# A change to a kernel

A Trainium2 kernel in raw Bass. Each change is traced through the code before it is run; then its result is given, and at the end why.

## The inputs

From the reference program:

~~~python
D_MODEL = 1024
BATCH = 1
SEQ = 256
DEPTH = 2
N_MIXERS = 2
N_MLA_LAYERS = (DEPTH + 1) // 2
N_SB_LAYERS = DEPTH // 2
BLOCK_Q = 128
EPS = 1e-6
MLA_HEADS = 8
MLA_Q_LORA = 384
MLA_KV_LORA = 256
MLA_NOPE = 128
MLA_ROPE = 64
MLA_V = 128
ROPE_THETA = 10000.0
POS_OFFSET_MAX = 4096
SB_HEADS = 8
SB_HEAD_DIM = D_MODEL // SB_HEADS
MEM_LEN = 256
MEM_HEADS = 4
MEM_HEAD_DIM = 128
D_FF = 4 * D_MODEL
NEG_BIG = -1e30
N_A_LAYERS = DEPTH // 2
N_B_LAYERS = DEPTH - N_A_LAYERS
ALPHA = (2.0 * DEPTH) ** 0.25
BETA = (8.0 * DEPTH) ** -0.25
LN_EPS = 1e-5
NEG_INF = -1e30
RET_HEADS = 4
RET_QK_DIM = D_MODEL // RET_HEADS
RET_V_DIM = 2 * D_MODEL // RET_HEADS
RET_CHUNK = 128
RET_IN = 2 * RET_HEADS * RET_QK_DIM + 2 * RET_HEADS * RET_V_DIM
NSA_HEADS = 16
NSA_GROUPS = 4
NSA_REP = NSA_HEADS // NSA_GROUPS
NSA_HEAD_DIM = D_MODEL // NSA_HEADS
N_BRANCH = 3
CMP_STRIDE = 16
CMP_LEN = 2 * CMP_STRIDE
CMP_HIDDEN = 256
SLC_BLOCK = 64
SLC_TOPK = 16
WINDOW = 512
Q_BLOCK = 128
def setup_inputs(seed=0):
    out = dict(first_inputs(seed))
    for name, value in second_inputs(seed + 1).items():
        if name != "x":
            out[name + "_2"] = value
    return out
def setup_inputs(seed=0):
    import zlib
    import numpy as np
    out = dict(_drawn_inputs(seed))
    spreads = {}
    factors = {'norm_mix': 3.725,
     'norm_cross': 8.0,
     'norm_mem': 7.554,
     'mla_g_q': 8.0,
     'mla_g_kv': 5.909,
     'ada_b_2': 3.32,
     'kv_ada_b_2': 29.213,
     'cmp_pe_2': 8.0,
     'cmp_b1_2': 62.566}
    for name, (base, spread) in spreads.items():
        noise = np.random.default_rng([zlib.crc32(name.encode()), seed]).standard_normal(out[name].shape)
        drawn = base * np.exp(spread * noise) if base else spread * noise
        out[name] = jnp.asarray(drawn.astype(out[name].dtype))
    for name, factor in factors.items():
        out[name] = (out[name] * factor).astype(out[name].dtype)
    return out
~~~

## The kernel

This version passes the check below. Parts that the changes do not touch are left out, as marked.

~~~python
import concourse.bass as bass
import numpy as np
from concourse import mybir
from contextlib import ExitStack
F32 = mybir.dt.float32
F32R = mybir.dt.float32r
I32 = mybir.dt.int32
U32 = mybir.dt.uint32
ALU = mybir.AluOpType
ACT = mybir.ActivationFunctionType
AX_X = mybir.AxisListType.X
P = 128
D = 1024
C = D // P
T = 256
TB = T // P
MEM = 256
D_FF = 4 * D
FF = D_FF // P
# ... lines 20 to 24 left out
NSA_H, NSA_G, NSA_D = 16, 4, 64
CMP_STRIDE, CMP_LEN, CMP_HID = 16, 32, 256
N_CMP = T // CMP_STRIDE - 1
PEER_H, N_KEYS, TOPK = 8, 128, 16
HC = PEER_H * 2
ROPE_THETA = 10000.0
EPS, LN_EPS = 1e-6, 1e-5
ALPHA = float((2.0 * DEPTH) ** 0.25)
MASKED = -1e30
LOWEST = -3.0e38
VECTOR_COLUMNS = [
    (0, "norm_mix"), (16, "norm_cross"), (32, "norm_mem"), (48, "norm_mlp"), (64, "norm_final"),
    (72, "mla_g_q"), (75, "mla_g_kv"), (128, "ln_g_2"), (160, "ln_b_2"), (192, "kv_ada_b_2"),
# ... lines 38 to 44 stand in the diff
    start, n = {}, 0
    for name, count in (("setup", 0), ("mla", 24), ("cross0", 6), ("mlp0", 16), ("sb", 12),
                        ("cross1", 6), ("mlp1", 16), ("retention", 24), ("groups", 12), ("route0", 18),
                        ("weigh0", T // 4), ("shared", 11), ("nsa", 5), ("route1", 18), ("weigh1", T // 4)):
        start[name] = n
        n += count
    return start
UNITS = first_units()
# ... lines 53 to 61 left out
PEER_TILES = [2 * 2 * FF + 16 + C + 32 + 2 * C + 16]
PEER_TILES.append(PEER_TILES[0] + 2 * P + 16)
def shape_constants():
    f = np.float32
    part = np.arange(P)
    eye = np.eye(P, dtype=f)
    iota = np.broadcast_to(np.arange(P, dtype=f), (P, P))
    q = part[:, None, None] + P * np.arange(TB)[None, :, None]
# ... lines 70 to 77 left out
    inv_col = inv_freq[(part % ROPE) % (ROPE // 2)][:, None]
    eps = np.stack([np.full(P, EPS, f), np.full(P, LN_EPS, f)], axis=1)
    keep = np.concatenate([eye, iota, np.ones((P, P), f), np.zeros((P, P), f), causal,
# ... lines 81 to 104 left out
class Count:
    def __init__(self):
        self.n = 0
    def up(self, k=1):
        self.n += k
        return self.n
def build(nc, I, out):
    with ExitStack() as ctx:
        def sb(name, shape, dt=F32):
            return ctx.enter_context(nc.sbuf_tensor(name, shape, dt))
        def sem(name):
            return ctx.enter_context(nc.semaphore(name))
        hT = sb("hT", [P, C, T])
        with ExitStack() as first_life:
            ring = first_life.enter_context(nc.sbuf_tensor("ring", [P, RING, PANEL], F32))
            xn = first_life.enter_context(nc.sbuf_tensor("xn", [P, C, T], F32))
            hot_rows = first_life.enter_context(nc.sbuf_tensor("hot_rows", [P, C, T], F32))
        tile_ring = sb("tile_ring", [P, RING, D])
        w_high = sb("w_high", [P, 2, D], F32R)
        w_low = sb("w_low", [P, 2, D], F32R)
        x_high = sb("x_high", [P, C, T], F32R)
        x_low = sb("x_low", [P, C, T], F32R)
        keep = sb("keep", [P, I["keep_const"].shape[1]])
        vecs = sb("vecs", [P, 3 * P])
        peT = sb("peT", [P, 2, CMP_LEN])
        mods = sb("mods", [P, MODS + 3 * C])
        shifts = mods[:, MODS:]
        cmp_w2 = sb("cmp_w2", [P, 2, 2, NSA_D])
        cmp_w2k = sb("cmp_w2k", [P, 2, 2, NSA_D])
        route = sb("route", [P, TB, 3, P])
# ... lines 135 to 141 stand in the diff
        ps = ctx.enter_context(nc.psum_tensor("ps", [P, 8, 512], F32))
        at = 0
        def const(n):
            nonlocal at
            at += n
            return keep[:, at - n:at]
        ident, iota, ones, zeros = const(P), const(P), const(P), const(P)
        causal = const(TB * T)
# ... lines 150 to 158 left out
        def region(start):
            pos = [start]
            def take(*dims):
                n = int(np.prod(dims))
                ap = arena[:, pos[0]:pos[0] + n]
                pos[0] += n
                assert pos[0] <= P * T
                if len(dims) == 2:
                    ap = ap.rearrange("p (a b) -> p a b", b=dims[1])
                if len(dims) == 3:
                    ap = ap.rearrange("p (a b c) -> p a b c", b=dims[1], c=dims[2])
                return ap
            take.pos = pos
            return take
# ... lines 173 to 223 left out
        score = [mem(HC, N_KEYS) for _ in range(TB)]
        comb = mem(PEER_H, TOPK * TOPK)
        equal = mem(PEER_H * TOPK, TOPK)
        top_v = mem(HC, TOPK)
        top_u = mem(HC, TOPK).bitcast(U32)
        top_i = mem(HC, TOPK)
        pick_v = mem(PEER_H, TOPK)
        pick_u = mem(PEER_H, TOPK).bitcast(U32)
        half_u = mem(2, PEER_H * TOPK).bitcast(U32)
        half_f = mem(2, PEER_H * TOPK)
        hot_row = hot_rows[:, :, :].rearrange("p a b -> p (a b)").rearrange("p (b t n) -> p b t n", b=2, n=P)
        hot_col = xn[:, :, :].rearrange("p a b -> p (a b)").rearrange("p (b t n) -> p b t n", b=2, n=P)
# ... lines 236 to 242 left out
        unit_done = sem("unit_done")
        unit_taken = sem("unit_taken")
        operand_ready = sem("operand_ready")
        dve_step = sem("dve_step")
        act_step = sem("act_step")
# ... lines 248 to 276 left out
        tile_used = sem("tile_used")
        keys_loaded = sem("keys_loaded")
        sums_open = sem("sums_open")
        high_ready = sem("high_ready")
        low_ready = sem("low_ready")
        row_high = sem("row_high")
        act_sums = sem("act_sums")
        gate_stored = sem("gate_stored")
# ... lines 285 to 292 stand in the diff
        def turned(b):
            return ps[:, (6, 3)[b % 2], :]
        def bank(u):
            return ps[:, u % BANKS, :]
        def bank2(u, n=T):
            return ps[:, u % BANKS, 0:2 * n].rearrange("p (a t) -> p a t", t=n)
        block = ctx.enter_context(nc.Block())
        @block.sync
        def _(sp):
            units = Count()
            bare = Count()
            issued = Count()
            freed = [None] * RING
            def panels(count, issue, free):
                n0 = issued.n
                issued.up(count)
                looped = count >= 2 * RING and count % RING == 0
                for i in range(RING if looped else count):
                    s = (n0 + i) % RING
# ... lines 312 to 315 left out
                if looped:
                    with sp.Fori(1, count // RING) as j:
                        for s in range(RING):
                            sp.wait_ge(*free((j - 1) * RING + s))
                            issue(j * RING + s, (n0 + s) % RING)
                    for i in range(count - RING, count):
                        freed[(n0 + i) % RING] = free(i)
            def by_unit(per_panel=1):
                u0 = units.n
                return lambda i: (unit_done, i * per_panel + (u0 + per_panel))
# ... lines 326 to 328 left out
            def columns(w, count, width=256, chunks=C):
                v = w.rearrange("(c p) n -> p c n", p=P)
                def issue(i, s):
                    sp.dma_start(ring[:, s, 0:chunks * width].rearrange("p (c n) -> p c n", n=width),
                                 v[:, :, bass.ds(i * width, width)]).then_inc(loaded[s], 16)
                panels(count, issue, by_unit())
                units.up(count)
            split, tile_freed = Count(), [None] * RING
# ... lines 337 to 342 left out
            def stream_tiles(count, issue, free=None):
                n0 = split.n
# ... lines 345 to 355 left out
            def row_tiles(w, count, free=None):
                v = w.rearrange("(i p) d -> i p d", p=P)
                stream_tiles(count, lambda i, s: sp.dma_start(tile_ring[:, s, :], v[i]).then_inc(tile_loaded[s], 16), free)
            def column_tiles(w, n_units, col=0):
                v = w.rearrange("(c p) n -> p c n", p=P)
                def issue(i, s):
                    sp.dma_start(tile_ring[:, s, :].rearrange("p (c n) -> p c n", n=P),
                                 v[:, :, bass.ds(i * P + col, P)]).then_inc(tile_loaded[s], 16)
# ... lines 364 to 426 left out
            def peer(l):
                column_tiles(I["peer_w_q_2"][l], 8)
                sp.wait_ge(unit_done, units.n - 7)
# ... lines 430 to 457 left out
            sp.wait_ge(unit_done, units.n - 7)
            sp.dma_start(b1_row, I["cmp_b1_2"].unsqueeze(0)).then_inc(b1_loaded, 16)
# ... lines 460 to 466 left out
            def issue_q(i, s):
                src = w_in[:, :, 512 * (i // 2):512 * (i // 2) + 512].rearrange("p c (e n) -> p c e n", e=2)
                dst = ring[:, s, :].rearrange("p (c r e d) -> p c r e d", r=2, e=2, d=NSA_D)
                for r in range(2):
                    for e in range(2):
                        col = P * (i % 2) + NSA_D * r
                        sp.dma_start(dst[:, :, r, e, :], src[:, :, e, col:col + NSA_D]).then_inc(loaded[s], 16)
# ... lines 474 to 494 left out
        def _(pool):
# ... lines 496 to 498 left out
                pool.dma_start(mod_tiles[:, s, :], v[i]).then_inc(mod_loaded[s], 16)
            for s in range(RING):
                load(s, s)
            with pool.Fori(1, MODS // RING) as j:
                for s in range(RING):
                    pool.wait_ge(mod_used, j * RING + (s + 1 - RING))
                    load(j * RING + s, s)
            pool.wait_ge(mod_used, MODS)
# ... lines 507 to 518 stand in the diff
            panels = Count()
            items, outs, hidden = Count(), Count(), Count()
            split = Count()
            def slot_ready(dmas=1):
                s = panels.n % RING
                panels.up()
                loads[s] += dmas
                pe.wait_ge(loaded[s], 16 * loads[s])
                return s
            def open_unit():
                u = units.n
                units.up()
                if u >= BANKS:
                    pe.wait_ge(unit_taken, u - BANKS + 1)
                return u
            def all_taken():
                pe.wait_ge(unit_taken, units.n)
            def wait_operand():
                pe.wait_ge(operand_ready, operands.up())
            def stream(count, body):
                if count >= 2 * RING and count % RING == 0:
                    s0, u0 = panels.n, units.n
                    with pe.Fori(0, count // RING) as j:
                        for k in range(RING):
                            s = (s0 + k) % RING
                            pe.wait_ge(loaded[s], j * 16 + 16 * (loads[s] + 1))
                            pe.wait_ge(unit_taken, j * RING + (u0 + k - BANKS + 1))
                            body(s, u0 + k).then_inc(unit_done, 1)
# ... lines 547 to 550 left out
                else:
                    for _ in range(count):
                        s = slot_ready()
                        u = open_unit()
                        body(s, u).then_inc(unit_done, 1)
            def feature_major(src, chunks=C):
# ... lines 557 to 587 left out
            def out_rows(count, src, dmas=1):
# ... lines 589 to 597 left out
                if count >= 2 * RING:
                    s0 = panels.n
# ... lines 600 to 614 left out
            def split_columns(count):
                n0, u0 = split.n, units.n
                with pe.Fori(0, count // BANKS) as j:
                    for k in range(2 * BANKS):
                        q, a = k // 2, k % 2
                        if a == 0:
                            pe.wait_ge(unit_taken, j * BANKS + (u0 + q - BANKS + 1))
                        pe.wait_ge(low_ready, j * (2 * BANKS) + (n0 + k + 1))
# ... lines 623 to 625 left out
                        mm.then_inc((tile_used, unit_done)[a], 1)
                split.up(2 * count)
                units.up(count)
            def split_rows(src, count):
                open_sums(src)
                n0 = split.n
                with pe.Fori(0, count // RING) as j:
                    for k in range(RING):
                        pe.wait_ge(low_ready, j * RING + (n0 + k + 1))
# ... lines 635 to 688 left out
            for i in range(3):
# ... lines 690 to 698 left out
                mm.then_inc(unit_done, 1)
            squares([range(QC), range(QC, QC + KVC)])
            wait_operand()
            for i in range(4):
# ... lines 703 to 709 left out
                mm.then_inc(unit_done, 1)
# ... lines 711 to 714 left out
                mm.then_inc(unit_done, 1)
            squares([range(C, 2 * C)])
            for i in range(2):
                s = slot_ready()
                w = ring[:, s, :].rearrange("p (c h n) -> p c h n", c=KVC, h=4)
                for pair in range(2):
# ... lines 721 to 725 left out
                    mm.then_inc(unit_done, 1)
                for b in range(TB):
# ... lines 728 to 731 left out
                    mm.then_inc(unit_done, 1)
# ... lines 733 to 735 left out
            nc.tensor.matmul(bank(u)[:, T:2 * T], rot_twice[0:ROPE, :], kpe[0:ROPE, :], start=True, stop=True).then_inc(unit_done, 1)
            for i in range(4):
                u = open_unit()
                nc.tensor.matmul(bank(u)[:, 0:T], rot, qpe[:, i, :], start=True, stop=True).then_inc(unit_done, 1)
# ... lines 740 to 752 left out
            def cross_and_mlp(l):
# ... lines 754 to 764 left out
                def weigh(h, pT, dst):
# ... lines 766 to 808 left out
            def peer(l):
# ... lines 810 to 813 left out
                for b in range(TB):
                    for i in range(4):
                        u = open_unit()
                        for k in range(4):
                            n = 4 * i + k
                            mm = nc.tensor.matmul(bank(u)[:, k * P:(k + 1) * P], pqT[:, n, b * P:(b + 1) * P],
                                                  keysT[:, n, :], start=True, stop=True)
                        mm.then_inc(unit_done, 1)
                all_taken()
                t0, n0 = l * P, split.n
                def tiles(j, begun=True):
                    for k in range(RING):
                        a = k % 2
                        pe.wait_ge(low_ready, j * RING + (n0 + k + 1))
                        if begun or k >= 2:
                            pe.wait_ge(gate_stored, j * RING + (t0 + k - 1))
                        for c in range(C):
                            mm = products(ps[:, 4 + a, 0:T], slice(c * P, (c + 1) * P), a, c, c == 0, c == C - 1)
                        mm.then_inc(act_sums, 1)
                tiles(0, begun=l > 0)
                with pe.Fori(1, P // RING) as j:
                    tiles(j)
                split.up(P)
                wait_operand()
                for b in range(TB):
                    u = open_unit()
                    for k in range(3):
                        mm = nc.tensor.transpose(bank(u)[:, k * P:(k + 1) * P], route[:, b, k, :], ident)
                    mm.then_inc(unit_done, 1)
                u0 = units.n
                assert u0 == UNITS[f"weigh{l}"]
# ... lines 845 to 851 stand in the diff
                            for t in range(4):
                                mm = nc.tensor.matmul(bank(u)[:, t * P:(t + 1) * P], hot_col[:, b, 4 * q + t, :],
                                                      hot_row[:, b, 4 * q + t, :], start=True, stop=True)
                            mm.then_inc(unit_done, 1)
                units.up(T // 4)
                all_taken()
                split_rows(gates, P)
            wait_operand()
# ... lines 860 to 863 left out
            for h in range(RET_H):
                u = open_unit()
                for kb in range(2):
                    for c in range(2):
                        n = 2 * h + c
                        mm = nc.tensor.matmul(bank(u)[:, kb * T:(kb + 1) * T - kb * P], KT[:, n, kb * P:(kb + 1) * P],
                                              QT[:, n, kb * P:T], start=c == 0, stop=c == 1)
                mm.then_inc(unit_done, 1)
                all_taken()
                for e2 in range(2):
                    u = open_unit()
                    for e in range(2):
                        col = h * RET_DV + (2 * e2 + e) * P
                        nc.tensor.matmul(bank(u)[:, e * T:(e + 1) * T], VR[:, 0, col:col + P], probT[:, 0, 0:T],
                                         start=True, stop=True)
                        mm = nc.tensor.matmul(bank(u)[:, e * T + P:(e + 1) * T], VR[:, 1, col:col + P], probT[:, 0, T:T + P],
                                              start=False, stop=True, skip_group_check=True)
                    mm.then_inc(unit_done, 1)
# ... lines 882 to 894 left out
            for c in range(2):
                for pair in range(2):
# ... lines 897 to 903 left out
                    mm.then_inc(unit_done, 1)
# ... lines 905 to 926 left out
            mm.then_inc(unit_done, 1)
# ... lines 928 to 932 left out
            mm.then_inc(unit_done, 1)
# ... lines 934 to 939 left out
            mm.then_inc(unit_done, 1)
            wait_operand()
            for i in range(4):
# ... lines 943 to 949 left out
                mm.then_inc(unit_done, 1)
# ... lines 951 to 973 left out
            def nsa_weigh(i, pT, dst):
# ... lines 975 to 979 left out
                cols = slice(g * NSA_D, (g + 1) * NSA_D)
# ... lines 981 to 990 left out
        def _(act):
            stats, items, steps, relus = Count(), Count(), Count(), Count()
            split, pairs, row_highs, opens = Count(), Count(), Count(), Count()
            A = nc.scalar.activation
# ... lines 995 to 999 left out
            def exponentials(n, width, causal_only):
                a0 = items.n
                for i in range(n + 2):
                    if i >= 2:
                        a, w = a0 + i - 2, width(i - 2)
                        act.wait_ge(probs_turned, a + 1)
                        dst, src = probT[:, a % 2, :], turned(a)
# ... lines 1007 to 1024 left out
            def cross_and_mlp(l, u0, rows0):
# ... lines 1026 to 1029 left out
                def relu_of(q, j, begun):
                    act.wait_ge(unit_done, j * BANKS + (u0 + q + 1))
                    if begun or q >= 2:
                        act.wait_ge(hidden_ready, j * BANKS + (r0 + q - 1))
                    A(relu[:, q % 2, :], ps[:, (u0 + q) % BANKS, :], ACT.Relu).then_inc(unit_taken, 1)
# ... lines 1035 to 1038 left out
            def high_columns(count, u0, tail=None):
                n0, p0 = split.n, pairs.n
                def high(k, j, begun=True):
                    act.wait_ge(tile_loaded[k % RING], j * 32 + 16 * (n0 // RING + k // RING + 1))
                    if begun or k >= 2:
                        if k % 2 == 0:
                            act.wait_ge(tile_used, j * BANKS + (p0 + k // 2))
                        else:
                            act.wait_ge(unit_done, j * BANKS + (u0 + k // 2))
                    A(w_high[:, k % 2, :], tile_ring[:, k % RING, :], ACT.Copy).then_inc(high_ready, 1)
# ... lines 1049 to 1057 left out
                n_it = count // BANKS
# ... lines 1059 to 1065 left out
            def high_rows(src, count, rows0):
                n0, r0 = split.n, row_highs.n
                act.wait_ge(sums_open, opens.up())
                def chunk(k, j):
                    A(x_high[:, k % RING, :], src[:, j * RING + k, :], ACT.Copy).then_inc(row_high, 1)
                def body(j, begun=True, ahead=True):
                    for k in range(RING):
                        act.wait_ge(tile_loaded[k], j * 16 + 16 * (n0 // RING + 1))
                        if begun or k >= 2:
                            act.wait_ge(panel_used, j * RING + (rows0 + k - 1))
                        A(w_high[:, k % 2, :], tile_ring[:, k, :], ACT.Copy).then_inc(high_ready, 1)
# ... lines 1077 to 1079 left out
                n_it = count // RING
# ... lines 1081 to 1088 left out
            A(c_wide, c_wide, ACT.Silu).then_inc(c_ready, 1)
            act.wait_ge(trig_asked, 1)
            A(cosT, trig[:, 0, :], ACT.Sin)
            A(sinT, trig[:, 1, :], ACT.Sin).then_inc(trig_ready, 1)
# ... lines 1093 to 1101 left out
            act.wait_ge(unit_done, UNITS["sb"] + 4)
            high_columns(8, UNITS["sb"] + 4)
            for i in range(SB_H + 1):
                if i < SB_H:
                    a = items.n + i
                    act.wait_ge(exp_asked, a + 1)
                    A(fail[:, a % 2, :], fail[:, a % 2, :], ACT.Exp).then_inc(act_step, 1)
                    act.wait_ge(act_step, steps.up())
                    A(fail[:, a % 2, :], fail[:, a % 2, :], ACT.Ln, bias=1.0).then_inc(exp_done, 1)
                if i >= 1:
                    a = items.n + i - 1
                    act.wait_ge(tail_ready, i)
                    A(prob[:, a % 3, :], prob[:, a % 3, :], ACT.Exp).then_inc(probs_ready, 1)
            items.up(SB_H)
            high_rows(oT, C, ROWS["sb"])
            cross_and_mlp(1, UNITS["mlp1"], ROWS["mlp1"])
            deviation([D], eps_rms)
            norms = Count()
            def layer_norm(m=None, high=False):
                n = norms.up() - 1
                for b in range(C // 2):
                    act.wait_ge(centered, n * C // 2 + b + 1)
                    pair = slice(2 * b, 2 * b + 2)
                    A(sq[:, pair, :], hT[:, pair, :], ACT.Square).then_inc(squared, 1)
# ... lines 1126 to 1128 left out
                for c in range(C):
                    act.wait_ge(normed, n * C + c + 1)
                    by = dict(bias=shifts[:, n * C + c:n * C + c + 1], scale=mods[:, m + 8 + c:m + 9 + c])
                    ins = A((whole_x if high else xn)[:, c, :], hT[:, c, :], ACT.Identity, **by)
                    if high:
                        ins = A(x_high[:, c, :], hT[:, c, :], ACT.Identity, **by)
                    ins.then_inc(modulated, 1)
            def peer(l):
                high_columns(8, UNITS[f"route{l}"])
# ... lines 1138 to 1143 stand in the diff
                        act.wait_ge(act_sums, j * BODY + (t0 + k - 1))
                    A(w_high[:, k % 2, :], tile_ring[:, k % RING, :], ACT.Copy).then_inc(high_ready, 1)
                def gelu(k, j):
                    act.wait_ge(act_sums, j * BODY + (t0 + k + 1))
                    A(gates[:, j * BODY + k, :], ps[:, 4 + k % 2, 0:T], ACT.Gelu_apprx_tanh).then_inc(gate_stored, 1)
                def tiles(j, ahead=True):
                    for k in range(BODY):
                        if k + 2 < BODY or ahead:
                            high(k + 2, j)
                        gelu(k, j)
                act.wait_ge(unit_done, UNITS[f"route{l}"] + 8)
# ... lines 1155 to 1183 stand in the diff
            high_columns(16, UNITS["retention"] + 8)
            act.wait_ge(unit_taken, UNITS["groups"])
            A(gT, gT, ACT.Silu).then_inc(silu_ready, 1)
            for h in range(RET_H):
                deviation([RET_DV], eps_ln)
            high_rows(oT, 2 * C, ROWS["retention"])
            layer_norm(24, high=True)
            peer(0)
            layer_norm(M_KV)
            for c in range(2):
                act.wait_ge(panel_used, ROWS["compression"] + 2 * (c + 1))
                A(hid_rows[:, c, :], ps[0:NSA_G * N_CMP, 4 + c, 0:CMP_HID], ACT.Gelu_apprx_tanh).then_inc(cmp_ready, 1)
            act.wait_ge(unit_taken, UNITS["route1"])
            A(gate, gate, ACT.Sigmoid).then_inc(silu_ready, 1)
# ... lines 1198 to 1203 left out
        def _(v):
            units, steps, means, items, outs = (Count() for _ in range(5))
            operands, silus, picks = (Count() for _ in range(3))
            stds, bare = Count(), Count()
            split, row_highs = Count(), Count()
            V = nc.vector
            def settle(k=1):
                v.wait_ge(dve_step, steps.up(k))
            def take(count, op, n=1):
                if count >= 2 * BANKS and count % BANKS == 0:
                    u0 = units.n
                    with v.Fori(0, count // BANKS) as j:
                        for k in range(BANKS):
                            v.wait_ge(unit_done, j * BANKS + (u0 + k + 1))
                            op(j * BANKS + k, u0 + k).then_inc(unit_taken, 1)
                    units.up(count)
                else:
                    for i in range(count):
                        v.wait_ge(unit_done, units.up())
                        op(i, units.n - 1).then_inc(unit_taken, 1)
# ... lines 1224 to 1227 left out
            def low_columns(count, op, done=unit_done, taken=unit_taken, looped=True, beside=None):
                n0, u0 = split.n, units.n
                def low(k, j):
                    v.wait_ge(high_ready, j * (2 * BANKS) + (n0 + k + 1))
                    V.tensor_tensor(w_low[:, k % 2, :], tile_ring[:, k % RING, :], w_high[:, k % 2, :].bitcast(F32),
                                    ALU.subtract).then_inc(low_ready, 1)
                def body(j, ahead=True):
                    for q in range(BANKS):
# ... lines 1236 to 1238 left out
                        v.wait_ge(done, j * BANKS + (u0 + q + 1))
                        op(j * BANKS + q, u0 + q if looped else u0 + j * BANKS + q).then_inc(taken, 1)
# ... lines 1241 to 1244 left out
                n_it = count // BANKS
# ... lines 1246 to 1254 left out
            def low_rows(src, count, beside=None):
                n0, r0 = split.n, row_highs.n
# ... lines 1257 to 1260 left out
                def body(j, ahead=True):
                    for k in range(RING):
                        v.wait_ge(high_ready, j * RING + (n0 + k + 1))
                        V.tensor_tensor(w_low[:, k % 2, :], tile_ring[:, k, :], w_high[:, k % 2, :].bitcast(F32),
                                        ALU.subtract).then_inc(low_ready, 1)
# ... lines 1266 to 1300 left out
            def soft_pre(i, scale, bias, w=T):
# ... lines 1302 to 1304 left out
                src = ps[:, 4 + a % 2, 0:TB * w]
                if bias is None:
                    V.tensor_scalar(p, src, scale, None, ALU.mult).then_inc(scores_taken, 1)
                else:
                    V.scalar_tensor_tensor(p, src, scale, bias, ALU.mult, ALU.add).then_inc(scores_taken, 1)
                v.wait_ge(scores_taken, a + 1)
                top = small[:, 16 + 2 * (a % 2):18 + 2 * (a % 2)]
                V.tensor_reduce(top, p.rearrange("p (b k) -> p b k", k=w), AX_X, ALU.max).then_inc(dve_step, 1)
                settle()
                V.tensor_scalar(small[:, 4 * (a % 2):4 * (a % 2) + 2], top, -1.0, None, ALU.mult).then_inc(exp_asked, 1)
            def soft_post(i, w=T, gates_of=None, one=None):
# ... lines 1316 to 1324 left out
                if gates_of is not None:
                    V.tensor_tensor(inv, inv, gates_of, ALU.mult).then_inc(dve_step, 1)
                    settle()
                V.tensor_tensor(p, p, inv.unsqueeze(2).broadcast_to([P, TB, w]), ALU.mult).then_inc(probs_ready, 1)
            def lift_turned(i):
                b = items.n + i
                v.wait_ge(probs_turned, b + 1)
                dst, src = probT[:, b % 2, :], turned(b)
                V.tensor_copy(dst[:, 0:T], src[:, 0:T])
                V.tensor_copy(dst[:, T + P:2 * T], src[:, T + P:2 * T]).then_inc(turned_taken, 1)
# ... lines 1335 to 1355 left out
            V.tensor_scalar(pos_f, pos_f, inv_col, None, ALU.mult).then_inc(dve_step, 1)
            settle()
            turns, wide = pe_tmp[:, 0:T], float(1.5 * 2 ** 23)
            V.tensor_scalar(turns, pos_f, float(1.0 / (2 * np.pi)), None, ALU.mult).then_inc(dve_step, 1)
            settle()
            V.tensor_scalar(turns, turns, wide, None, ALU.add).then_inc(dve_step, 1)
# ... lines 1362 to 1385 left out
            V.tensor_copy(lat[:, 4, :], ps[:, (units.n - 1) % BANKS, 0:T]).then_inc(unit_taken, 1)
            v.wait_ge(unit_taken, units.n)
# ... lines 1388 to 1408 left out
            for i in range(5):
                v.wait_ge(unit_done, units.up())
                z = bank(units.n - 1)
                if i == 0:
                    V.tensor_tensor(kpe, z[:, 0:T], cosT, ALU.mult).then_inc(dve_step, 1)
                    V.tensor_tensor(pe_tmp[:, 0:T], z[:, T:2 * T], sinT, ALU.mult).then_inc(unit_taken, 1)
                    dst = kpe
                else:
                    dst = qpe[:, i - 1, :]
                    V.tensor_tensor(dst, dst, cosT, ALU.mult).then_inc(dve_step, 1)
                    V.tensor_tensor(pe_tmp[:, 0:T], z[:, 0:T], sinT, ALU.mult).then_inc(unit_taken, 1)
                settle()
                v.wait_ge(unit_taken, units.n)
# ... lines 1422 to 1429 left out
            def modulation(a):
                m0 = made.n
                each = a * RING
                def beside(k, j):
                    for i in range(a):
# ... lines 1435 to 1437 left out
                        V.scalar_tensor_tensor(z, z, 1.0, c_wide, ALU.mult, ALU.mult,
                                               accum_out=mods[:, bass.ds(m, 1)]).then_inc(mod_used, 1)
                return beside
            def modulations():
                v.wait_ge(mod_used, MODS)
                V.tensor_tensor(mods[:, 0:M_KV], mods[:, 0:M_KV], vecs[:, V_ADAB:V_ADAB + M_KV], ALU.add).then_inc(dve_step, 1)
                V.tensor_tensor(mods[:, M_KV:MODS], mods[:, M_KV:MODS], vecs[:, V_KVB:V_KVB + 16], ALU.add).then_inc(dve_step, 1)
# ... lines 1445 to 1458 left out
            def cross_and_mlp(l):
# ... lines 1460 to 1471 left out
                u0 = units.n
# ... lines 1473 to 1493 left out
            def sb_pre(i):
# ... lines 1495 to 1497 left out
                V.scalar_tensor_tensor(p, ps[:, 4 + a % 2, :], float(HD ** -0.5), strict,
                                       ALU.mult, ALU.add).then_inc(scores_taken, 1)
                v.wait_ge(scores_taken, a + 1)
                V.scalar_tensor_tensor(fail[:, a % 2, :], p, -1.0, p, ALU.mult, ALU.min).then_inc(exp_asked, 1)
            def sb_post(i):
# ... lines 1503 to 1505 left out
                V.scalar_tensor_tensor(f, p, 0.0, f, ALU.max, ALU.add).then_inc(dve_step, 1)
# ... lines 1507 to 1512 left out
                V.tensor_tensor(p, p, cum, ALU.add).then_inc(tail_ready, 1)
# ... lines 1514 to 1520 left out
            def modulate(m, dst=xn):
                for c in range(C):
                    ins = V.tensor_scalar(dst[:, c, :], hT[:, c, :], mods[:, m + 8 + c:m + 9 + c], mods[:, m + c:m + c + 1],
                                          ALU.mult, ALU.add)
                return ins
            def layer_norm(g, n, panels, high=False):
                V.tensor_scalar(hT[:, :, :], hT[:, :, :], ALPHA, None, ALU.mult).then_inc(dve_step, 1)
                settle()
                v.wait_ge(panel_used, bare.up(panels))
                for b in BANK_ORDER:
                    for c in (2 * b, 2 * b + 1):
                        ins = V.scalar_tensor_tensor(hT[:, c, :], ps[:, 4 + b, (c % 2) * T:(c % 2 + 1) * T],
                                                     mods[:, g + c:g + c + 1], hT[:, c, :], ALU.mult, ALU.add)
# ... lines 1534 to 1536 left out
                V.tensor_scalar(rstd[:, T:2 * T], ps[:, 7, 0:T], 1.0 / D, None, ALU.mult).then_inc(dve_step, 1)
                settle()
                mean = rstd[:, T:2 * T].unsqueeze(1).broadcast_to([P, 2, T])
                for b in range(C // 2):
                    pair = hT[:, 2 * b:2 * b + 2, :]
                    V.tensor_tensor(pair, pair, mean, ALU.subtract).then_inc(centered, 1)
# ... lines 1543 to 1545 left out
                for c in range(C):
                    V.scalar_tensor_tensor(hT[:, c, :], hT[:, c, :], vecs[:, V_LNG + 8 * n + c:V_LNG + 8 * n + c + 1],
                                           rstd[:, 0:T], ALU.mult, ALU.mult).then_inc(normed, 1)
                if n < 3:
                    for c in range(C):
                        v.wait_ge(modulated, n * C + c + 1)
                        if high:
                            ins = V.tensor_tensor(x_low[:, c, :], whole_x[:, c, :], x_high[:, c, :].bitcast(F32), ALU.subtract)
                    if high:
                        operand(ins)
                v.wait_ge(normed, n * C + C)
                for c in range(C):
                    ins = V.tensor_scalar(hT[:, c, :], hT[:, c, :], vecs[:, V_LNB + 8 * n + c:V_LNB + 8 * n + c + 1],
                                          None, ALU.add)
                    if n == 3 and c % 4 == 3:
                        ins.then_inc(out_ready, 1)
# ... lines 1562 to 1620 stand in the diff
                V.tensor_reduce(total, w, AX_X, ALU.add).then_inc(dve_step, 1)
# ... lines 1622 to 1641 stand in the diff
                def rows_ahead(j, b):
                    v.wait_ge(unit_done, j * 4 + (u0 + 2 * b - 2))
                    rows_of(b, j * 16 + b * 8)
                def weight(j, b):
                    for q in range(2):
                        u = u0 + 2 * b + q
                        v.wait_ge(unit_done, j * 4 + (u + 1))
                        g = gates[:, :, bass.ds(j * 16 + (8 * b + 4 * q), 4)]
                        V.tensor_tensor(g, ps[:, u % BANKS, :].rearrange("p (t i) -> p i t", i=P), g,
                                        ALU.mult).then_inc(unit_taken, 1)
                rows_ahead(0, 0)
                with v.Fori(0, T // 16 - 1) as j:
# ... lines 1654 to 1662 left out
                split.up(P)
# ... lines 1664 to 1668 left out
            def rotated_or_gate(i, u):
# ... lines 1670 to 1672 left out
                wide = [t.unsqueeze(1).broadcast_to([P, 2, T]) for t in (ret_cos, ret_sin)]
                cs, sn = ret_t[:, 0, :], ret_t[:, 1, :]
                v.wait_ge(unit_taken, u)
                V.tensor_tensor(cs.rearrange("p (a t) -> p a t", t=T), z, wide[0], ALU.mult).then_inc(dve_step, 1)
                V.tensor_tensor(sn.rearrange("p (a t) -> p a t", t=T), z, wide[1], ALU.mult).then_inc(dve_step, 1)
# ... lines 1678 to 1685 left out
            v.wait_ge(unit_taken, units.n)
            for h in range(RET_H):
                own = oT[:, 4 * h:4 * h + 4, :]
# ... lines 1689 to 1696 left out
                V.tensor_tensor(own, own, rstd[:, (h % 2) * T:(h % 2 + 1) * T].unsqueeze(1).broadcast_to([P, 4, T]),
                                ALU.subtract).then_inc(dve_step, 1)
# ... lines 1699 to 1701 left out
            for h in range(RET_H):
                own = oT[:, 4 * h:4 * h + 4, :]
# ... lines 1704 to 1708 left out
                V.tensor_tensor(own, own, rstd[:, 0:T].unsqueeze(1).broadcast_to([P, 4, T]), ALU.mult).then_inc(dve_step, 1)
# ... lines 1710 to 1726 left out
            v.wait_ge(unit_taken, units.n)
            v.wait_ge(pe_loaded, 64)
            for c in range(2):
                for g in range(NSA_G):
                    for odd in range(2):
                        half = slice(odd * NSA_D, (odd + 1) * NSA_D)
                        mine = g // 2 * 2 + (g % 2 ^ odd)
                        for part in range(2):
                            at = part * CMP_STRIDE
                            src = raw[half, c, mine, at:at + N_CMP * CMP_STRIDE].rearrange("p (n l e) -> p e l n", e=2, l=CMP_STRIDE // 2)
# ... lines 1737 to 1750 left out
            scale = float(NSA_D ** -0.5)
# ... lines 1752 to 1803 left out
~~~

## The check

Each version is built for the chip and then run in the instruction-level simulator with its race detector on. The run must end, and the outputs must be finite and agree with the reference within bounds. A version can fail by a data race, a semaphore race, a deadlock, NaN or inf, wrong values, a read of memory that it has not written, or a refusal by the build. The simulator fills memory that was never written with NaN and refuses most reads of bytes that still belong to an earlier tile.

## Change 1, to the kernel above

~~~diff
--- before.py
+++ after.py
@@ -38,7 +38,6 @@
     (256, "ada_b_2"),
 ]
 RING = 4
-ACT_ROWS = 7
 PANEL = 2048
 BANKS = 4
 def first_units():
@@ -135,7 +134,6 @@
         spare = sb("spare", [P, 4 * T])
         slots = spare[:, 0:3 * T].rearrange("p (k t) -> p k t", t=T)
         spread = sb("spread", [P, 4 * T])
-        minus = spread[:, 0:3 * T].rearrange("p (k t) -> p k t", t=T)
         std, rstd = spread[:, 0:2 * T], spread[:, 2 * T:4 * T]
         small = sb("small", [P, 64])
         arena = sb("arena", [P, P * T])
@@ -285,8 +283,8 @@
         routed = sem("routed")
         pick_exp = sem("pick_exp")
         row_hot = sem("row_hot")
-        row_diff = sem("row_diff")
-        act_row_hot = sem("act_row_hot")
+        col_diff = sem("col_diff")
+        col_hot = sem("col_hot")
         out_ready = sem("out_ready")
         stored = sem("stored")
         BANK_ORDER = (3, 0, 1, 2)
@@ -507,12 +505,14 @@
             pool.dma_start(ret_const, I["ret_const"]).then_inc(ret_loaded, 16)
             pool.wait_ge(const_loaded, 32)
             for l in range(DEPTH):
-                n0 = PEER_TILES[l]
-                with pool.Fori(0, P // RING) as j:
-                    for k in range(RING):
-                        pool.wait_ge(high_ready, j * RING + (n0 + k + 1))
-                        nc.gpsimd.tensor_tensor(w_low[:, k % 2, :], tile_ring[:, k, :], w_high[:, k % 2, :].bitcast(F32),
-                                                ALU.subtract).then_inc(low_ready, 1)
+                u0 = UNITS[f"weigh{l}"]
+                pool.wait_ge(unit_taken, u0)
+                wide = iota.unsqueeze(1).broadcast_to([P, 8, P])
+                with pool.Fori(0, T // 16) as j:
+                    for b in range(2):
+                        pool.wait_ge(unit_done, j * 4 + (u0 + 2 * b - 2))
+                        cols = slots[:, 1, bass.ds(j * 16 + b * 8, 8)].unsqueeze(2).broadcast_to([P, 8, P])
+                        nc.gpsimd.tensor_tensor(hot_col[:, b, :, :], wide, cols, ALU.subtract).then_inc(col_diff, 1)
         @block.tensor
         def _(pe):
             units, operands, loads = Count(), Count(), [0] * RING
@@ -845,7 +845,7 @@
                 with pe.Fori(0, T // 16) as j:
                     for b in range(2):
                         pe.wait_ge(row_hot, j * 2 + (l * T // 8 + b + 1))
-                        pe.wait_ge(act_row_hot, j * 2 + (l * T // 8 + b + 1))
+                        pe.wait_ge(col_hot, j * 2 + (l * T // 8 + b + 1))
                         for q in range(2):
                             u = u0 + 2 * b + q
                             pe.wait_ge(unit_taken, j * 4 + (u - BANKS + 1))
@@ -1138,6 +1138,7 @@
                 t0, n0 = l * P, split.n
                 BODY = 2 * RING
                 n_it = P // BODY
+                free_tiles = (P * T // 2 + HC * T + HC * N_KEYS) // (BODY * T)
                 def high(k, j, begun=True):
                     act.wait_ge(tile_loaded[k % RING], j * 32 + 16 * (n0 // RING + k // RING + 1))
                     if begun or k >= 2:
@@ -1155,29 +1156,21 @@
                 for k in range(2):
                     high(k, 0, begun=False)
                 tiles(0)
-                with act.Fori(1, n_it // 2) as j:
+                with act.Fori(1, free_tiles) as j:
                     tiles(j)
                 act.wait_ge(routed, l + 1)
-                with act.Fori(n_it // 2, n_it - 1) as j:
+                A(route[:, :, 2, :], route[:, :, 2, :], ACT.Exp).then_inc(pick_exp, 1)
+                with act.Fori(free_tiles, n_it - 1) as j:
                     tiles(j)
                 tiles(n_it - 1, ahead=False)
-                A(route[:, :, 2, :], route[:, :, 2, :], ACT.Exp).then_inc(pick_exp, 1)
-                u0 = UNITS[f"weigh{l}"]
-                act.wait_ge(unit_taken, u0)
-                def half_rows(j, b):
-                    d0 = l * T // 8 + b
-                    act.wait_ge(unit_done, j * 4 + (u0 + 2 * b - 2))
-                    for k in range(8 - ACT_ROWS, 8):
-                        ins = A(hot_row[:, b, k, :], iota, ACT.Abs, bias=minus[:, 0, bass.ds(j * 16 + (8 * b + k), 1)])
-                    ins.then_inc(row_diff, 1)
-                    act.wait_ge(row_diff, j * 2 + (d0 + 1))
-                    for k in range(8 - ACT_ROWS, 8):
-                        t = bass.ds(j * 16 + (8 * b + k), 1)
-                        ins = A(hot_row[:, b, k, :], hot_row[:, b, k, :], ACT.Relu, bias=slots[:, 2, t], scale=minus[:, 2, t])
-                    ins.then_inc(act_row_hot, 1)
+                s0 = steps.n
                 with act.Fori(0, T // 16) as j:
                     for b in range(2):
-                        half_rows(j, b)
+                        act.wait_ge(col_diff, j * 2 + (l * T // 8 + b + 1))
+                        A(hot_col[:, b, :, :], hot_col[:, b, :, :], ACT.Abs).then_inc(act_step, 1)
+                        act.wait_ge(act_step, j * 2 + (s0 + b + 1))
+                        A(hot_col[:, b, :, :], hot_col[:, b, :, :], ACT.Relu, bias=1.0, scale=-1.0).then_inc(col_hot, 1)
+                steps.up(T // 8)
                 split.up(P)
                 high_rows(gates, P, ROWS[f"experts{l}"])
             act.wait_ge(unit_done, UNITS["retention"] + 8)
@@ -1562,59 +1555,93 @@
                 return ins
             def peer(l):
                 low_columns(8, copy_pair(pqT))
+                n0, tiles = split.n, Count()
+                def low(k, j=0):
+                    v.wait_ge(high_ready, j * RING + (n0 + k + 1))
+                    V.tensor_tensor(w_low[:, k % 2, :], tile_ring[:, k % RING, :], w_high[:, k % 2, :].bitcast(F32),
+                                    ALU.subtract).then_inc(low_ready, 1)
+                def tile():
+                    low(tiles.up() - 1)
+                def tile_every(few, r):
+                    if r % few == few - 1:
+                        tile()
+                for _ in range(2):
+                    tile()
                 for b in range(TB):
                     take(4, lambda i, u: V.tensor_copy(score[b][:, 4 * i:4 * i + 4, :], bank(u).rearrange("p (k n) -> p k n", n=P)))
                 v.wait_ge(unit_taken, units.n)
-                def top16(src, value, index, n):
+                def top16(src, value, index, n, few):
                     for half in range(2):
                         lot = slice(8 * half, 8 * half + 8)
                         for r in range(n):
                             ins = V.max(value[:, r, lot], src[:, r, :])
-                        ins.then_inc(dve_step, 1)
+                            if r == n - 1:
+                                ins.then_inc(dve_step, 1)
+                            tile_every(few, r)
                         settle()
                         for r in range(n):
                             ins = V.max_index(index[:, r, lot], value[:, r, lot], src[:, r, :])
-                        ins.then_inc(dve_step, 1)
+                            if r == n - 1:
+                                ins.then_inc(dve_step, 1)
+                            tile_every(few, r)
                         settle()
                         if half == 0:
                             for r in range(n):
                                 ins = V.match_replace(src[:, r, :], value[:, r, lot], src[:, r, :], LOWEST)
-                            ins.then_inc(dve_step, 1)
+                                if r == n - 1:
+                                    ins.then_inc(dve_step, 1)
+                                tile_every(few, r)
                             settle()
                 for b in range(TB):
-                    top16(score[b], top_v, top_u, HC)
+                    top16(score[b], top_v, top_u, HC, 5)
                     V.tensor_copy(top_i, top_u)
                     pairs = top_v.rearrange("p (h c) k -> p h c k", c=2)
-                    V.tensor_tensor(comb.rearrange("p h (a b) -> p h a b", b=TOPK),
-                                    pairs[:, :, 0, :].unsqueeze(3).broadcast_to([P, PEER_H, TOPK, TOPK]),
-                                    pairs[:, :, 1, :].unsqueeze(2).broadcast_to([P, PEER_H, TOPK, TOPK]),
-                                    ALU.add).then_inc(dve_step, 1)
-                    settle()
-                    top16(comb, pick_v, pick_u, PEER_H)
+                    for part in range(2):
+                        hs = slice(PEER_H // 2 * part, PEER_H // 2 * (part + 1))
+                        V.tensor_tensor(comb[:, hs, :].rearrange("p h (a b) -> p h a b", b=TOPK),
+                                        pairs[:, hs, 0, :].unsqueeze(3).broadcast_to([P, PEER_H // 2, TOPK, TOPK]),
+                                        pairs[:, hs, 1, :].unsqueeze(2).broadcast_to([P, PEER_H // 2, TOPK, TOPK]),
+                                        ALU.add).then_inc(dve_step, 1)
+                        tile()
+                    settle(2)
+                    top16(comb, pick_v, pick_u, PEER_H, 3)
                     flat = pick_u.rearrange("p h k -> p (h k)")
                     V.tensor_scalar(half_u[:, 0, :], flat, 4, None, ALU.logical_shift_right)
                     V.tensor_scalar(half_u[:, 1, :], flat, 15, None, ALU.bitwise_and).then_inc(dve_step, 1)
                     settle()
                     V.tensor_copy(half_f, half_u).then_inc(dve_step, 1)
+                    tile()
                     settle()
                     for c in range(2):
-                        V.tensor_tensor(equal, iota[:, 0:TOPK].unsqueeze(1).broadcast_to([P, PEER_H * TOPK, TOPK]),
-                                        half_f[:, c, :].unsqueeze(2).broadcast_to([P, PEER_H * TOPK, TOPK]),
-                                        ALU.is_equal).then_inc(dve_step, 1)
-                        settle()
-                        e4 = equal.rearrange("p (h k) a -> p h k a", k=TOPK)
                         idx = top_i.rearrange("p (h c) k -> p h c k", c=2)[:, :, c, :]
-                        V.tensor_tensor(e4, e4, idx.unsqueeze(2).broadcast_to([P, PEER_H, TOPK, TOPK]),
-                                        ALU.mult).then_inc(dve_step, 1)
-                        settle()
-                        V.tensor_reduce(route[:, b, c, :], equal, AX_X, ALU.add).then_inc(dve_step, 1)
-                        settle()
+                        for part in range(2):
+                            hs = slice(PEER_H // 2 * part, PEER_H // 2 * (part + 1))
+                            own = equal[:, P // 2 * part:P // 2 * (part + 1), :]
+                            V.tensor_tensor(own, iota[:, 0:TOPK].unsqueeze(1).broadcast_to([P, P // 2, TOPK]),
+                                            half_f[:, c, P // 2 * part:P // 2 * (part + 1)].unsqueeze(2).broadcast_to([P, P // 2, TOPK]),
+                                            ALU.is_equal).then_inc(dve_step, 1)
+                            tile()
+                            settle()
+                            e4 = own.rearrange("p (h k) a -> p h k a", k=TOPK)
+                            V.tensor_tensor(e4, e4, idx[:, hs, :].unsqueeze(2).broadcast_to([P, PEER_H // 2, TOPK, TOPK]),
+                                            ALU.mult).then_inc(dve_step, 1)
+                            tile()
+                            settle()
+                            V.tensor_reduce(route[:, b, c, P // 2 * part:P // 2 * (part + 1)], own, AX_X, ALU.add).then_inc(dve_step, 1)
+                            tile()
+                            settle()
                     ins = V.tensor_tensor(route[:, b, 2, :].rearrange("p (h k) -> p h k", k=TOPK), pick_v,
                                           pick_v[:, :, 0:1].broadcast_to([P, PEER_H, TOPK]), ALU.subtract)
                     if b == 0:
                         ins.then_inc(dve_step, 1)
                         settle()
                 ins.then_inc(routed, 1)
+                assert tiles.n < P - RING
+                while tiles.n % RING:
+                    tile()
+                with v.Fori(tiles.n // RING, P // RING - 1) as j:
+                    for k in range(RING):
+                        low(k, j)
                 v.wait_ge(pick_exp, picks.up())
                 w = route[:, :, 2, :].rearrange("p b (h k) -> p b h k", k=TOPK)
                 total = small[:, 44:60].rearrange("p (b h) -> p b h", h=PEER_H)
@@ -1622,20 +1649,15 @@
                 settle()
                 V.reciprocal(small[:, 44:60], small[:, 44:60]).then_inc(dve_step, 1)
                 settle()
+                for k in range(RING):
+                    low(P - RING + k)
                 operand(V.tensor_tensor(w, w, total.unsqueeze(3).broadcast_to([P, TB, PEER_H, TOPK]), ALU.mult))
-                def lift_slots(i, u):
-                    z = bank(u)[:, 0:3 * P].rearrange("p (k t) -> p k t", t=P)
-                    V.tensor_scalar(minus[:, :, i * P:(i + 1) * P], z, -1.0, None, ALU.mult).then_inc(dve_step, 1)
-                    settle()
-                    return V.tensor_copy(slots[:, :, i * P:(i + 1) * P], z)
-                take(2, lift_slots)
+                take(2, lambda i, u: V.tensor_copy(slots[:, :, i * P:(i + 1) * P],
+                                                   bank(u)[:, 0:3 * P].rearrange("p (k t) -> p k t", t=P)))
                 v.wait_ge(unit_taken, units.n)
                 u0 = units.n
-                wide = iota.unsqueeze(1).broadcast_to([P, 8, P])
                 def rows_of(b, t):
-                    cols = slots[:, 1, bass.ds(t, 8)].unsqueeze(2).broadcast_to([P, 8, P])
-                    V.tensor_tensor(hot_col[:, b, :, :], wide, cols, ALU.is_equal)
-                    for k in range(8 - ACT_ROWS):
+                    for k in range(8):
                         ins = V.tensor_scalar(hot_row[:, b, k, :], iota, slots[:, 0, bass.ds(t + k, 1)],
                                               slots[:, 2, bass.ds(t + k, 1)], ALU.is_equal, ALU.mult)
                     ins.then_inc(row_hot, 1)
~~~

### Trace

1. The diff, hunk by hunk.
 - `ACT_ROWS` and `minus` (an alias of `spread`) go.
 - Semaphores `row_diff`, `act_row_hot` are replaced by `col_diff`, `col_hot`.
 - Pool no longer makes `w_low` for expert tiles. It now writes `hot_col[:, b]` as `iota - slots[:, 1]`.
 - PE waits `col_hot` in place of `act_row_hot`.
 - ACT gets `free_tiles`, moves the `Exp` ahead of the late tiles, and turns `hot_col` into one-hots by Abs and Relu.
 - DVE interleaves `low` tiles with routing, splits `comb` and `equal` work in halves, drops `minus` and the `hot_col` write, and writes all 8 rows of `hot_row`.

2. Sizes. `free_tiles` = (16384 + 16·256 + 16·128) // (8·256) = 22528 // 2048 = 11. `n_it` = 16. ACT therefore runs body 0, bodies 1 to 10, the wait on `routed`, `Exp`, bodies 11 to 14, then body 15.

3. Do gates overwrite live scratch? Before `routed`, gelu stores tiles 0 to 87, arena columns 0 to 22527. Formerly it was 0 to 16383. The added range has the size of 16·T plus 16·128, the sizes of `pqT` and `keysT` as the score matmuls index them. The `mem` start and first takes are left out. The visible takes from `score` on add up to 4096 + 2048 + 2048 + 768 + 256 + 512 = 9728, and 22528 + 9728 = 32256, below 32768, so the formula fits that layout. The readers of `pqT` and `keysT` are PE score matmuls. These precede `all_taken()`, which waits for DVE's copies of their results, and `act_sums` comes from later matmuls. Gelu of tile 64 waits `act_sums` for tile 64, so those reads are finished. From tile 88 on, `routed` covers the rest: its increment is on the last op reading `pick_v`, behind settled reads of the other scratch.

4. Can DVE and ACT block each other at `routed`? Count the DVE tiles. Start: 2. `top16(score, 16, few 5)` emits at r = 4, 9, 14 in five loops: 15. The `comb` halves: 2. `top16(comb, 8, few 3)` emits at r = 2, 5 in five loops: 10. `half_f`: 1. The `equal` work: 2·2·3 = 12. That is 40 per b, so 82 before `routed`. ACT's body 10 ends with `high(k + 2, j)` at tile 80 + 9 = 89, so 90 highs can exist before its wait. However, gelu 87 needs lows up to 87. After `routed`, DVE continues with 82 and 83 to reach 84, then `Fori(21, 31)` covers 84 to 123, with no wait on ACT but `high_ready`. ACT gets through gelu 87, finds `routed` met, issues `Exp`, and goes on. The assertion is 82 < 124. No cycle.

5. The first tiles. DVE calls `tile()` twice before taking scores. Highs 0 and 1 use `begun=False` and need no `act_sums`. High 2 needs expert tile 0 on PE, behind `all_taken()`, hence the score copies. Only low 0 and 1 precede those copies, so nothing closes a loop. The SP lines that issue expert tiles are left out; no printed line ties tiles 0 and 1 to the scores being taken.

6. Middle and last tiles. For tile 40: `wait_ge(high_ready, n0 + 41)`, slots 40 % 4 = 0 and 40 % 2 = 0. High 40 waited `act_sums` at t0 + 39, meaning PE finished tile 38, so overwriting `w_low[0]` is ordered too. In `Fori` at j = 21, k = 0 the wait is n0 + 85, tile 84. The last four run with k = 124 to 127 after `pick_exp`, which ACT raised before body 11. PE's `wait_operand()` stands after all its tiles, and `operand(...)` after low 127. `n0` is DVE's `split.n` and `split.up(P)` remains after the weigh loop, so later counts agree.

7. Settles. In `top16` the increment sits on r = n − 1, once per loop, matching `settle()`. The `comb` halves give two increments and `settle(2)`. Each `equal` step gives one with one settle; `low` uses `low_ready` and does not disturb `dve_step`. Is a step value consumed before an unsettled write? `top_i` is copied without an increment, but several later ops of the in-order queue are settled before `idx` is read.

8. Shapes. `comb[:, hs, :]` is [P, 4, 256] against [P, 4, 16, 16] broadcasts. `own` is [P, 64, 16]; `e4` is [P, 4, 16, 16], with `idx[:, hs, :].unsqueeze(2)` [P, 4, 1, 16] broadcast. Columns 64·part to 64·part + 63 are heads 4·part to 4·part + 3, so halves line up and `route[:, b, c, ...]` is filled by two reductions of 64.

9. `Exp` on `route[:, :, 2, :]`: b = 0 is settled, b = 1 carries `routed`. DVE reads it only after `pick_exp`; its intervening lows do not touch `route`. Closed.

10. Pool. `wait_ge(unit_taken, u0)` with u0 = `UNITS["weigh.."]` implies both `slots` copies, since PE asserts the same u0 after the two transpose units. `hot_col` lies in `xn`, whose allocation was released in `first_life`. By sizes, 32 + 8 + 8 KiB released equals `tile_ring` + `w_high` + `w_low` + `x_high` + `x_low`, which suggests that `xn` sits on `x_high`. PE's expert products read `x_high`, but the transposes come later on PE, and the Trainium skill's TensorE page has matmuls complete in program order. Those reads precede `unit_taken` = u0.
 Operands are F32 SBUF, [P, 8, 128], with step-0 broadcasts; Pool touches no PSUM, and each core reads only its own partitions.

11. Buffer reuse. Waits are `j*4 + (u0 + 2b − 2)`: j=0 gives u0 − 2 and u0, already met. j=1, b=0 gives u0 + 2: units u0 and u0 + 1, the readers of buffer 0, are done. j=15, b=1 gives u0 + 60, the readers of j=14, b=1. ACT's in-place writes precede `col_hot`, hence those matmuls, so Pool's overwrite follows them.

12. ACT chain. `col_diff` at j·2 + l·32 + b + 1: Pool makes 32 per layer, so j=15, b=1 needs 32 or 64. Abs raises `act_step`, the wait is j·2 + s0 + b + 1, and `steps.up(32)` accounts for 16·2. The self-wait is the fence for the in-place read. `col_hot` has the same counts on PE. The removed ACT wait on `unit_taken` u0 is replaced through Pool's.
 Values: relu(1 − |iota − col|) is 1 at equality and 0 at integer distance at least 1. `route` indices are sums with one nonzero integer term, small enough for fp32. `bias=1.0` is a form already used with `Ln`.

13. `rows_of` now writes k = 0 to 7 on DVE alone, with one `row_hot` increment. The weight now sits entirely in `hot_row` via `slots[:, 2]`, and `hot_col` is unweighted, so the product is unchanged. `minus` has no remaining printed reader. After the loop, `high_rows` writes `x_high` only after `sums_open`, which PE raises after `all_taken()`.

14. Weighing. The riskiest access is the early gate store of tiles 64 to 87 over the query and key range; PE order ahead of `act_sums` closes it, provided the unprinted takes follow the formula. The tile handshake (82 lows against 90 highs, and no DVE wait on ACT other than `high_ready` before `pick_exp`) also closes. No fault was found, so the forecast is that the version passes, with residual doubt in the omitted layout and SP lines.

Verdict before the run: it passes the check (chance of passing: 86 in 100).

### Result

The version passed the check. It also gave the right result on a Trainium2 chip.

## Why change 1 passed

A near version deadlocked:

~~~text
DeadlockException: Deadlock detected!
simulate(): machine quiescent with 10 timeline(s) still parked — deadlock:
  Core 0: DVE waits for ACT, ACT waits for DVE.
  The program has branches, so an instruction said to be still to come may never run.
  Core 0: DVE is stuck at I-10951 (TensorTensor, kernel.py:1561): high_ready (Sem153) is 306 and must be >= 307. ACT I-7407 (Activation, kernel.py:1146) would add 1, but comes 6 instructions after I-7391, where ACT is stuck; 85 more instructions would add to it.
[cut]
~~~

From that version to this one:

~~~diff
--- before.py
+++ after.py
@@ -1594,5 +1594,5 @@
                             settle()
                 for b in range(TB):
-                    top16(score[b], top_v, top_u, HC, 4)
+                    top16(score[b], top_v, top_u, HC, 5)
                     V.tensor_copy(top_i, top_u)
                     pairs = top_v.rearrange("p (h c) k -> p h c k", c=2)
~~~

The deciding place is DVE's expert-tile work before `ins.then_inc(routed, 1)`. With `free_tiles` = 22528 // 2048 = 11, ACT runs bodies 0 to 10 and issues highs 0 to 89, then stands at `act.wait_ge(routed, l + 1)`. DVE may therefore need at most 90 highs before `routed`. That bound comes from the code.

`top16(score[b], top_v, top_u, HC, 5)` emits 3 tiles in each of five loops. One b gives 15 + 2 + 10 + 1 + 12 = 40, so 2 + 80 = 82 tiles precede `routed`, 8 under the bound.

The near version's 4 emits at r = 3, 7, 11, 15: 20 per call, 45 per b, 92 in all. Its 91st `low` needs `n0 + 91`. `PEER_TILES[0]` is 128 + 16 + 8 + 32 + 16 + 16 = 216, so that is 307, and 216 + 90 = 306: exactly the message's two values, in layer 0. The awaited Activation stands at the `high` copy, 6 instructions after the one where ACT is stuck. That one is likely the `routed` wait, which the message does not name. DVE waits for a high beyond `routed`, and ACT waits for `routed`.

After `routed`, lows 82 to 123 wait only on `high_ready`; the last four also stand behind `pick_exp`, which ACT raises right after its `routed` wait, so the passing version drains.

The trace in hindsight. Step 4 decided it: 82 lows against 90 highs, both recounted as right, and the near version fails by the same count, 92 against 90. Step 3 rested on left-out `mem` takes, step 5 on left-out SP lines, step 10 on a placement inferred from sizes, and step 13 on the unprinted body of `open_sums`. The pass settles in the simulator the doubts about the SP order and the arena layout for this version. The correct result on the chip is reported separately.

To carry over. When one engine's work is interleaved into a chain that another engine waits on, count the items consumed before the signal against those the other engine issues before its wait on it.
